# Three-layer network: linear recurrence, biased attention, and a gated mixed-branch expert layer

A Trainium2 kernel in raw Bass, and a series of changes to it. Each change is traced through the code, then its result is given.

The kernel records instructions for TensorE, VectorE, ScalarE and GpSimd in Python; an operation recorded with `do` increments a counter, its engine's own unless another is given, one recorded with `run` increments none, and a Token of a counter value is what another engine waits on. Weights stream through a six-slot ring that TensorE consumes in order, and `Banks` keeps for each of the eight PSUM banks the token of its last reader. In the third layer the recurrent branch handles KR = 4 column tiles with three pieces: `prepare` fills one of two units, `invert` inverts the triangular blocks level by level, and `finish` produces the output. `prepare` and `finish` are generators that `between()` advances inside `invert`. A further generator, `background`, issues the projections for attention, pooling and gates into the reserved bank `FILL` = 7, a few matmuls at a time through `fill`.

## The inputs

The reference program's inputs, by name, type and shape:

~~~text
x: float32 [1, 256, 1024]
c: float32 [1, 1024]
mod_w: float32 [2, 1024, 6144]
mod_b: float32 [2, 6144]
norm_mix: float32 [2, 1024]
norm_ffn: float32 [2, 1024]
lru_w_in: float32 [1, 1024, 2560]
lru_conv_w: float32 [1, 4, 1280]
lru_conv_b: float32 [1, 1280]
lru_w_gates: float32 [1, 5, 256, 512]
lru_b_gates: float32 [1, 2, 1280]
lru_lambda: float32 [1, 1280]
lru_w_out: float32 [1, 1280, 1024]
kv_mod_w: float32 [1024, 2048]
kv_mod_b: float32 [2048]
kv_norm: float32 [1024]
w_kv: float32 [1024, 1024]
attn_w_q: float32 [1, 1024, 1024]
attn_w_o: float32 [1, 1024, 1024]
rel_bias: float32 [8, 32]
ffn_w_gate: float32 [2, 1024, 2816]
ffn_w_up: float32 [2, 1024, 2816]
ffn_w_down: float32 [2, 2816, 1024]
final_norm: float32 [1024]
norm_mix_2: float32 [1, 1024]
w_in_2: float32 [1, 1024, 6272]
shift_prev_2: float32 [1, 1920]
shift_next_2: float32 [1, 1920]
rwkv_w0_2: float32 [1, 2, 512]
rwkv_w2_2: float32 [1, 2, 64, 512]
rwkv_a0_2: float32 [1, 2, 512]
rwkv_a2_2: float32 [1, 2, 64, 512]
rwkv_g2_2: float32 [1, 128, 512]
rwkv_k_k_2: float32 [1, 512]
rwkv_k_a_2: float32 [1, 512]
rwkv_r_k_2: float32 [1, 512]
rwkv_ln_w_2: float32 [1, 512]
rwkv_ln_b_2: float32 [1, 512]
vres_v0_2: float32 [0, 512]
vres_w1_2: float32 [0, 1024, 32]
vres_w2_2: float32 [0, 32, 512]
pool_w_2: float32 [1, 4, 128, 128]
pool_scale_2: float32 [1, 512]
q_norm_2: float32 [1, 64]
k_norm_2: float32 [1, 64]
w_branch_rwkv_2: float32 [1, 512, 1024]
w_branch_pool_2: float32 [1, 512, 1024]
w_branch_attn_2: float32 [1, 512, 1024]
w_out_2: float32 [1, 1024, 1024]
norm_ffn_2: float32 [1, 1024]
router_2: float32 [1, 1024, 16]
exp_gate_2: float32 [1, 16, 1024, 1024]
exp_up_2: float32 [1, 16, 1024, 1024]
exp_down_2: float32 [1, 16, 1024, 1024]
norm_final_2: float32 [1024]
~~~

## The kernel

This version passes the check below. Parts that the changes do not touch are left out, as marked.

~~~python
import contextlib
import math
import numpy as np
import concourse.bass as bass
from concourse import mybir
F32 = mybir.dt.float32
ALU = mybir.AluOpType
ACT = mybir.ActivationFunctionType
AX = mybir.AxisListType.X
P = 128
T = 256
NT = T // P
D = 1024
KD = D // P
LRU = 1280
KL = LRU // P
LRU_HEADS = 5
FF = 2816
KF = FF // P
HEADS, KV_HEADS, HD = 8, 4, 128
BUCKETS, MAX_DIST = 32, 128
NEG = -1e30
RW = 512
KR = RW // P
RWKV_COLS, POOL_W, ATT_COLS, GATE_COLS = 1920, 512, 768, 3072
WINDOWS = (2, 4, 8, 16)
EXPERTS, EFF, CAP = 16, 1024, 32
EPS = 1e-6
LN_EPS = 64e-5
SLOTS = 6
TPC = 16
FIRST, LAST = 4, 3
LEVELS = 7
def columns():
    sizes = [
        ("c", KD), ("mod_b", 112), ("norm_mix0", KD), ("norm_mix1", KD), ("norm_ffn0", KD), ("norm_ffn1", KD),
        ("kv_norm", KD), ("final_norm", KD), ("conv_w", 4 * KL), ("conv_b", KL), ("b_gates", 2 * KL),
        ("lambda", KL), ("norm_mix_2", KD), ("shift_prev", 15), ("shift_next", 15), ("w0", 2 * KR),
        ("a0", 2 * KR), ("k_k", KR), ("k_a", KR), ("r_k", KR), ("ln_w", KR), ("ln_b", KR), ("pool_scale", KR),
        ("q_norm", 1), ("k_norm", 1), ("norm_ffn_2", KD), ("norm_final", KD), ("rel_bias", HEADS),
        ("w2", RW), ("a2", RW), ("g2", RW), ("pool_w", 4 * P), ("router", KD * EXPERTS),
        ("eps", 1), ("ln_eps", 1), ("zero", 1), ("one", 1), ("iota", CAP),
        ("ident", P), ("ones", P), ("blk", P), ("pair", P), ("half", P),
        ("cos", T), ("sin", T), ("inv_cnt", 4 * T), ("onehot", 2 * T),
        ("strict", 2 * P), ("incl", 2 * P), ("level", LEVELS * P),
    ]
    at, out = 0, {}
    for name, n in sizes:
        out[name] = (at, n)
        at += n
    return out, at
COLS, NCOLS = columns()
SEGMENTS = [
    ("mods_0", 16 * KD), ("lru_in_mods_1_2", (20 + 32) * KD), ("lru_gates", LRU_HEADS * 8), ("lru_out", KD * KL),
    ("ffn0_gu_mods_3_6", (2 * KF + 64) * KD), ("ffn0_down", KD * KF), ("k", KV_HEADS * KD), ("v", KV_HEADS * KD),
    ("q", HEADS * KD), ("o", KD * HEADS), ("ffn1_gu", 2 * KF * KD), ("ffn1_down", KD * KF),
    ("in2_main", 25 * KD), ("gates", 24 * KD), ("branches", 24 * KR), ("out2", KD * KD), ("experts", EXPERTS * 3 * KD * KD),
]
def mod_steps(n, n_all, blocks):
    return blocks * KD * (n + 1) // n_all - blocks * KD * n // n_all
NTILES = sum(n for _, n in SEGMENTS)
NCHUNKS = NTILES // TPC
assert NTILES % TPC == 0
class Counter:
    def __init__(self, sem):
        self.sem, self.count = sem, 0
class Loop:
    def __init__(self, n):
        self.n, self.entry, self.per = n, {}, {}
class Token:
    def __init__(self, counter, value, loop):
        self.counter, self.value, self.loop = counter, value, loop
class Later:
    def __init__(self):
        self.tok = None
class Engine:
    def __init__(self, prog, name, counter):
        self.prog, self.name, self.c = prog, name, counter
        self.ops, self.seen = [], {}
    def wait(self, *toks):
        for t in toks:
# ... lines 82 to 86 left out
            if isinstance(t, Later):
                self.ops.append(("wait", t, self.prog.loop))
                continue
            key = (id(t.counter), id(t.loop))
            if self.seen.get(key, -1) < t.value:
                self.seen[key] = t.value
                self.ops.append(("wait", t, self.prog.loop))
    def do(self, fn, *toks, counter=None):
        self.wait(*toks)
        c = counter or self.c
        c.count += 1
        self.ops.append(("op", fn, c))
        return Token(c, c.count, self.prog.loop)
    def run(self, fn, *toks):
        self.wait(*toks)
        self.ops.append(("op", fn, None))
    def last(self):
        return Token(self.c, self.c.count, self.prog.loop) if self.c.count else None
    def emit(self, e, ops=None, i=None):
# ... lines 106 to 127 left out
class Program:
    def __init__(self, nc, ctx):
        self.nc, self.ctx, self.loop = nc, ctx, None
        self.counters = []
        self.pe, self.dve, self.act, self.pool = [
            Engine(self, n, self.counter(n)) for n in ("pe_done", "dve_done", "act_done", "pool_done")]
        self.engines = [self.pe, self.dve, self.act, self.pool]
    def counter(self, name):
        c = Counter(self.ctx.enter_context(self.nc.semaphore(name)))
        self.counters.append(c)
        return c
    def all_join(self):
        last = [e.last() for e in self.engines]
        for e in self.engines:
            e.wait(*last)
    @contextlib.contextmanager
    def repeat(self, n):
# ... lines 145 to 165 left out
    def __init__(self, banks):
        self.banks, self.reader, self.at, self.held = banks, [None] * len(banks), 0, set()
    def take(self, hold=False):
        while self.at in self.held:
            self.at = (self.at + 1) % len(self.banks)
        b = self.at
        self.at = (b + 1) % len(self.banks)
        if hold:
            self.held.add(b)
        return b, self.banks[b], self.reader[b]
    def release(self, b, reader):
        self.held.discard(b)
        self.reader[b] = reader
class Feed:
    def __init__(self, prog, ring):
        self.prog, self.ring = prog, ring
        self.filled = [prog.counter(f"filled{s}") for s in range(SLOTS)]
        self.freed = prog.counter("freed")
        self.tiles = 0
    def tile(self, n=1):
        k = self.tiles % TPC
        assert k + n <= TPC
        s = self.tiles // TPC % SLOTS
        if k == 0:
            c = self.filled[s]
            c.count += 16
            self.prog.pe.wait(Token(c, c.count, self.prog.loop))
        self.tiles += n
        return self.ring[:, (s * TPC + k) * P:(s * TPC + k + n) * P]
    def ends_chunk(self):
        return self.tiles % TPC == 0
class Arena:
    def __init__(self, t, n):
        self.t, self.n, self.at, self.high = t, n, 0, 0
    def take(self, n):
        a = self.t[:, self.at:self.at + n]
        self.at += n
        self.high = max(self.high, self.at)
        assert self.at <= self.n, (self.at, self.n)
        return a
def tiles(ap, n):
    return ap.rearrange("p (a b) -> p a b", b=n)
def build(nc, weights, packed, x_in, bias_scratch, out):
    with contextlib.ExitStack() as ctx:
        pr = Program(nc, ctx)
        PE, V, A, G = pr.pe, pr.dve, pr.act, pr.pool
        def sbuf(name, n):
            return ctx.enter_context(nc.sbuf_tensor(name, [P, n], F32))
# ... lines 214 to 223 left out
        NAR = (nc.sbuf_bytes_remaining // 4 - 64) if not callable(nc.sbuf_bytes_remaining) else nc.sbuf_bytes_remaining() // 4 - 64
        arena = Arena(sbuf("arena", NAR), NAR)
        banks = Banks([ctx.enter_context(nc.psum_tensor(f"bank{b}", [P, 512], F32)) for b in range(8)])
# ... lines 227 to 232 left out
        def col(name, j=0, n=1):
            a = COLS[name][0] + j
            return pk[:, a:a + n]
# ... lines 236 to 238 left out
        def mm(out, lhsT, rhs, start, stop, *toks, signal=False, weight=False):
            fn = lambda e, i: e.matmul(out(i) if callable(out) else out, lhsT, rhs(i) if callable(rhs) else rhs,
                                       start=start, stop=stop, skip_group_check=True)
            if weight and feed.ends_chunk():
                return PE.do(fn, *toks, counter=feed.freed)
            if signal:
                return PE.do(fn, *toks)
            PE.run(fn, *toks)
        def flip(out, in_, *toks, signal=True):
            n = in_.shape[0]
            fn = lambda e, i: e.transpose(out, in_, ident[0:n, 0:n])
            if signal:
                return PE.do(fn, *toks)
            PE.run(fn, *toks)
        def r(x, i):
            return x(i) if callable(x) else x
        def tt(eng, out, a, b, op, *toks):
            return eng.do(lambda e, i: e.tensor_tensor(r(out, i), r(a, i), r(b, i), op), *toks)
        def ts(eng, out, a, s1, s2, op0, op1, *toks):
            return eng.do(lambda e, i: e.tensor_scalar(r(out, i), r(a, i), r(s1, i), r(s2, i), op0, op1)
                          if s2 is not None else e.tensor_scalar(r(out, i), r(a, i), r(s1, i), None, op0), *toks)
        def stt(out, a, s, b, op0, op1, *toks):
            return V.do(lambda e, i: e.scalar_tensor_tensor(out=r(out, i), in0=r(a, i), scalar=r(s, i), in1=r(b, i),
                                                           op0=op0, op1=op1), *toks)
        def act(out, in_, f, *toks, **kw):
            return A.do(lambda e, i: e.activation(r(out, i), r(in_, i), f, **{k: r(v, i) for k, v in kw.items()}), *toks)
        def copy(eng, out, in_, *toks):
            if eng is A:
                return act(out, in_, ACT.Copy, *toks)
            if callable(out) or callable(in_):
                return eng.do(lambda e, i: e.tensor_scalar(r(out, i), r(in_, i), 1.0, None, ALU.mult), *toks)
            return eng.do(lambda e, i: e.tensor_copy(out, in_), *toks)
        def recip(out, in_, *toks):
            return V.do(lambda e, i: e.reciprocal(r(out, i), r(in_, i)), *toks)
        def sigmoid(out, in_, *toks, half_bias=None):
            kw = {"scale": 0.5}
            if half_bias is not None:
                kw["bias"] = half_bias
            t = act(out, in_, ACT.Tanh, *toks, **kw)
            return ts(V, out, out, 0.5, 0.5, ALU.mult, ALU.add, t)
        def linear(n_tiles, kt, rhs, ready, read):
            for n in range(n_tiles):
                b, bank, before = banks.take()
                for k in range(kt):
                    w = feed.tile()
                    t = mm(bank[:, 0:T], w, rhs(k), k == 0, k == kt - 1, before if k == 0 else None, ready(k),
                           signal=k == kt - 1, weight=True)
                banks.reader[b] = read(n, bank[:, 0:T], t)
            return t
        def linear_steps(n_tiles, kt, rhs, ready, read, b):
            for n in range(n_tiles):
                for k in range(kt):
                    t = mm(banks.banks[b][:, 0:T], feed.tile(), rhs(k), k == 0, k == kt - 1, banks.reader[b] if k == 0 else None,
                           ready(k), signal=k == kt - 1, weight=True)
                    if k == kt - 1:
                        banks.reader[b] = read(n, banks.banks[b][:, 0:T], t)
                    yield
        def squares(*toks):
            b, bank, before = banks.take(hold=True)
            for k in range(KD):
                q = act(hT[:, k, :], xT[:, k, :], ACT.Square, *toks) if k % 2 else \
                    tt(V, hT[:, k, :], xT[:, k, :], xT[:, k, :], ALU.mult, *toks)
                t = mm(bank[:, 0:T], ones, hT[:, k, :], k == 0, k == KD - 1, before, q, signal=k == KD - 1)
            return b, t
        def inv_sqrt(buf, src, scale, eps, eps_col, n, *toks):
            y, z, w = buf[:, 0:n], buf[:, n:2 * n], buf[:, 2 * n:3 * n]
            t0 = ts(V, z, src, scale, eps, ALU.mult, ALU.add, *toks)
# ... lines 306 to 310 left out
            return tt(V, y, y, w, ALU.mult, t)
        def modulated(dst, g_name, shift, scale, sums):
            b, t = sums
            tg = stt(gain[:, :], scale, 1.0, col(g_name, 0, KD), ALU.add, ALU.mult, PE.last()) if scale is not None else \
# ... lines 315 to 327 left out
            def add_square():
                n, q = pending.pop(0)
                return mm(sbank[:, 0:T], ones, hT[:, n, :], n == 0, n == KD - 1, s_before, q, signal=True)
            def read(n, ps, t):
                g = gate if isinstance(gate, float) else gate[:, n:n + 1]
                t = t_new = stt(xT[:, n, :], ps, g, xT[:, n, :], ALU.mult, ALU.add, t)
                pending.append((n, act(hT[:, n, :], xT[:, n, :], ACT.Square, t)))
                if n:
                    add_square()
                return t_new
            linear(KD, kt, rhs, ready, read)
            return sb_, add_square()
        def swiglu(h, ready, gate, fill=None):
# ... lines 341 to 344 left out
            for f in range(KF):
                bg, gbank, g_before = banks.take()
                bu, ubank, u_before = banks.take()
                for bank, before in ((gbank, g_before), (ubank, u_before)):
                    for k in range(KD):
                        w = feed.tile()
# ... lines 351 to 364 left out
        def staggered(n, *stages):
            for i in range(n + max(o for o, _ in stages)):
                for o, f in stages:
                    if 0 <= i - o < n:
                        f(i - o)
# ... lines 370 to 380 left out
        t_silu = copy(V, tiles(silu32[:, :], 32), wide, t)
        PE.wait(t_silu)
        def mod_blocks(*blocks):
            for b in blocks:
                bk, bank, before = banks.take(hold=True)
                for k in range(KD):
                    for j in range(4):
                        w = feed.tile(4)
# ... lines 389 to 399 left out
                banks.reader[bk] = tt(V, pick(mod[:, 16 * b:16 * b + 16]), cols, pick(col("mod_b", 16 * b, 16)), ALU.add, t1)
                V.wait(V.last())
                yield
        def steps(gen, n):
            for _ in range(n):
                next(gen)
        steps(mod_blocks(0), KD)
        def mods(layer, j):
            return mod[:, layer * 48 + j * KD:layer * 48 + (j + 1) * KD]
        arena.at = 0
        y_br = arena.take(KL * T)
        XW = T + 3
# ... lines 412 to 479 left out
        pr.all_join()
        def ffn(layer, sums, fill=None):
            h = modulated(hT, f"norm_ffn{layer}", mods(layer, 3), mods(layer, 4), sums)
            sums = swiglu(hT, h, mods(layer, 5), fill)
            pr.all_join()
            return sums
# ... lines 486 to 488 left out
        KT = tiles(arena.take(KV_HEADS * T), T)
        VV = tiles(arena.take(NT * KV_HEADS * HD), KV_HEADS * HD)
        QT = tiles(arena.take(HEADS * T), T)
        OT = tiles(arena.take(HEADS * T), T)
        HB = [tiles(arena.take(HEADS * T), T) for _ in range(NT)]
# ... lines 494 to 497 left out
        banks.reader[b] = copy(A, brow, bank[0:HEADS, :], t)
        A.wait(A.last())
        s_bias_w.count = 16
        A.ops.append(("op16", lambda e, i: e.dma_start(bias_scratch, brow), s_bias_w))
# ... lines 502 to 518 left out
        for k in range(KD):
            w = feed.tile(4)
# ... lines 521 to 528 left out
        SC = HD ** -0.5
        NBUF = 4
# ... lines 531 to 543 left out
        def to_keys(i):
# ... lines 545 to 550 left out
            for kt in range(m + 1):
                t1 = flip(bank[:, kt * P:(kt + 1) * P], pb[:, kt * P:(kt + 1) * P], t, before)
            p_free[i] = t1
            t_pt[i] = banks.reader[b] = copy(A, pt[:, 0:nk], bank[:, 0:nk], t1, pt_free.get(i - NBUF))
# ... lines 555 to 568 left out
        h = modulated(hT, "norm_mix_2", None, None, squares(t))
        arena.at = 0
        yaT = arena.take(KR * T)
        ybT = arena.take(KR * T)
        ycT = arena.take(KR * T)
        keep = arena.at
        arena.at = KR * T
        raw = arena.take(15 * T)
        TW = T + 2
        stage = [arena.t[:, arena.n - (2 - j) * TW:arena.n - (1 - j) * TW] for j in range(2)]
        mid = arena.take(15)
        t_z = G.do(lambda e, i: e.memset(stage[0], 0.0))
        t_z = G.do(lambda e, i: e.memset(stage[1], 0.0))
        t = tt(V, mid, col("shift_prev", 0, 15), col("shift_next", 0, 15), ALU.add)
        t_mid = ts(V, mid, mid, -1.0, 1.0, ALU.mult, ALU.add, t)
        st_free = [t_z, t_z]
        def shift_read(n, ps, t):
            st = stage[n % 2]
            t1 = copy(A, st[:, 1:T + 1], ps, t, st_free[n % 2])
            o = raw[:, n * T:(n + 1) * T]
# ... lines 589 to 593 left out
        pr.all_join()
        rT, kT_, vT = raw[:, 0:KR * T], raw[:, KR * T:2 * KR * T], raw[:, 2 * KR * T:3 * KR * T]
        wd, ad, gd = [raw[:, (12 + j) * T:(13 + j) * T] for j in range(3)]
        half0 = arena.take(4 * KR)
        omk = arena.take(KR)
        ts(V, half0, col("w0", 0, 4 * KR), 0.5, None, ALU.mult, None)
        ts(V, omk, col("k_a", 0, KR), -1.0, 1.0, ALU.mult, ALU.add)
        act(wd, wd, ACT.Tanh)
        t_gd = sigmoid(gd, gd)
        pr.all_join()
        class Unit:
            def __init__(self):
                self.QR = [arena.take(2 * NT * P) for _ in range(2)]
                self.BT = [arena.take(T) for _ in range(2)]
                self.CT = [arena.take(T) for _ in range(2)]
                self.BCtok = arena.take(4 * P)
                self.Btok, self.Ctok = self.BCtok[:, 0:2 * P], self.BCtok[:, 2 * P:4 * P]
                self.psc = [arena.take(1) for _ in range(2)]
                self.ksum, self.vs = arena.take(T), arena.take(T)
                self.XT = [arena.take(4 * P) for _ in range(2)]
                self.MB = [arena.take(4 * P) for _ in range(2)]
        units = [Unit(), Unit()]
        LTb, Bm, Xb, Tb, LCb, MCb = [[arena.take(4 * P) for _ in range(2)] for _ in range(6)]
        Rb, Ub = arena.take(2 * P), arena.take(2 * P)
        sbd = [arena.take(P) for _ in range(2)]
        kk, sq, w_, a_, f_, u_, inv_, iw_ = [arena.take(T) for _ in range(8)]
        ym, y2, bo = [arena.take(T) for _ in range(3)]
        zero = col("zero").to_broadcast([P, P])
        strict, incl = tiles(col("strict", 0, 2 * P), P), tiles(col("incl", 0, 2 * P), P)
        level = tiles(col("level", 0, LEVELS * P), P)
        id4 = ident.unsqueeze(1).to_broadcast([P, 4, P])
        v4 = lambda ap: ap.rearrange("p (d h n) -> p d h n", d=2, h=2)
        B = banks.banks
        tail_done = [None] * KR
        att_ = arena.take(6 * T)
        att = tiles(att_, T)
        PW = 16 + T
        zb = tiles(arena.take(4 * PW), PW)
        t_zb0 = G.do(lambda e, i: e.memset(zb[:, :, :], 0.0))
        gates = [arena.take(T), mod_rows[:, 0:T], mod_rows[:, T:2 * T], silu32[:, :], stage[0][:, 0:T], stage[1][:, 0:T]]
        n_early = len(gates)
        assert arena.at <= arena.n - 2 * TW
        for j in range(24 - n_early):
            gates.append(arena.t[:, keep + j * T:keep + (j + 1) * T])
        keep += (24 - n_early) * T
        t_att, t_zb, t_gates = [], [], []
        FILL = 7
        banks.held.add(FILL)
        def keep_token(toks, t):
            toks.append(t)
            return t
        def background():
            src, ready = (lambda k: hT[:, k, :]), (lambda k: h[k])
            yield from linear_steps(6, KD, src, ready, lambda n, ps, t: keep_token(t_att, copy(A, att[:, n, :], ps, t)), FILL)
            yield from linear_steps(4, KD, src, ready, lambda n, ps, t: keep_token(t_zb, copy(A, zb[:, n, 8:8 + T], ps, t, t_zb0)), FILL)
            yield from linear_steps(24, KD, src, ready, lambda n, ps, t: keep_token(t_gates, act(gates[n], ps, ACT.Tanh, t, scale=0.5)), FILL)
        filler = background()
        left = [(10 + n_early) * KD]
        def fill(n):
            for _ in range(min(n, left[0])):
                next(filler)
                left[0] -= 1
        def tile(s, d):
            return s if d == 0 else 1 - s
        def bank(b):
            return B[b], banks.reader[b]
        def prepare(ct, un):
            sl = slice(ct * T, (ct + 1) * T)
            k_, r_, v_ = kT_[:, sl], rT[:, sl], vT[:, sl]
            if ct >= 1:
                A.wait(units[(ct - 1) % 2].t_ops)
            if ct >= 2:
                for e in (V, A):
                    e.wait(tail_done[ct - 2])
            t = ts(V, kk, k_, col("k_k", ct), None, ALU.mult, None)
            t_sq = tt(V, sq, kk, kk, ALU.mult, t)
            b6, before = bank(6)
            for m in range(NT):
                t = flip(b6[:, m * P:(m + 1) * P], v_[:, m * P:(m + 1) * P], before)
            un.t_vs = banks.reader[6] = copy(A, un.vs, b6[:, 0:T], t)
            w2, a2 = col("w2", ct * P, P), col("a2", ct * P, P)
            yield
            b6, before = bank(6)
            t = mm(b6[:, 0:T], blk, sq, True, True, t_sq, before, signal=True)
            t = banks.reader[6] = ts(V, sq, b6[:, 0:T], 1e-24, None, ALU.max, None, t)
            t = act(sq, sq, ACT.Sqrt, t)
            t = recip(sq, sq, t)
            t_kk = tt(V, kk, kk, sq, ALU.mult, t)
            un.t_ops = []
            for d in range(2):
                lo = 64 * d
                yield
                b6, before = bank(6)
                mm(b6[:, 0:T], w2[lo:lo + 64, :], wd[lo:lo + 64, :], True, True, before)
                t = mm(b6[:, T:2 * T], a2[lo:lo + 64, :], ad[lo:lo + 64, :], True, True, signal=True)
                t_a = act(w_, b6[:, 0:T], ACT.Tanh, t, *un.t_ops, scale=0.5, bias=half0[:, d * KR + ct:d * KR + ct + 1])
                t, t_a = t_a, act(a_, b6[:, T:2 * T], ACT.Tanh, scale=0.5, bias=half0[:, (2 + d) * KR + ct:(2 + d) * KR + ct + 1])
                banks.reader[6] = t_a
                t = ts(V, w_, w_, 0.5, 0.5, ALU.mult, ALU.add, t)
                t_w = act(w_, w_, ACT.Exp, t, scale=-math.exp(-0.5))
                t_a = ts(V, a_, a_, 0.5, 0.5, ALU.mult, ALU.add, t_a)
                t = ts(V, u_, a_, col("k_a", ct), omk[:, ct:ct + 1], ALU.mult, ALU.add, t_a)
                t_kd = tt(V, u_, u_, k_, ALU.mult, t)
                if d == 0:
                    t_ks = copy(V, un.ksum, u_, t_kd)
                else:
                    t_ks = tt(V, un.ksum, un.ksum, u_, ALU.add, t_kd, t_ks)
                yield
                for m in range(NT):
                    ws, fs = w_[:, m * P:(m + 1) * P], f_[:, m * P:(m + 1) * P]
                    if d:
                        ws, fs = ws[:, ::-1], fs[:, ::-1]
                    t = V.do(lambda e, i, ws=ws, fs=fs: e.tensor_tensor_scan(fs, ws, zero, 1.0, ALU.mult, ALU.add), t_w)
                t_inv = recip(inv_, f_, t)
                t_iw = recip(iw_, w_, t_w)
                yield
                mid_ = [m * P + (63 if d == 0 else 64) for m in range(NT)]
                first, second = (0, 1) if d == 0 else (1, 0)
                end = first * P + (P - 1 if d == 0 else 0)
                t = tt(V, un.psc[d], f_[:, end:end + 1], inv_[:, mid_[first]:mid_[first] + 1], ALU.mult, t_inv)
                un.t_ps = tt(V, un.psc[d], un.psc[d], f_[:, mid_[second]:mid_[second] + 1], ALU.mult, t)
                last = []
                for m in range(NT):
                    ms = slice(m * P, (m + 1) * P)
# ... lines 718 to 720 left out
                    t1 = stt(q, f_[:, ms], im, kk[:, ms], ALU.mult, ALU.mult, t_kk)
                    t2 = stt(un.BT[d][:, ms], inv_[:, ms], fm, kk[:, ms], ALU.mult, ALU.mult)
                    last.append(stt(un.CT[d][:, ms], inv_[:, ms], fm, u_[:, ms], ALU.mult, ALU.mult))
                    last.append(tt(V, q, q, iw_[:, ms], ALU.mult, t1, t_iw))
                    last.append(tt(V, un.BT[d][:, ms], un.BT[d][:, ms], a_[:, ms], ALU.mult, t2))
                    if m == 0:
                        yield
                un.t_ops.append(last[-1])
            yield
            b6, before = bank(6)
            for j, src in enumerate((un.BT, un.CT)):
                for d in range(2):
                    m = tile(0, d)
                    t = flip(b6[:, (2 * j + d) * P:(2 * j + d + 1) * P], src[d][:, m * P:(m + 1) * P], *un.t_ops, before)
            un.t_tok = banks.reader[6] = copy(A, un.BCtok, b6[:, :], t)
        def gram(bb, un, left, s, hh, *toks):
            for d in range(2):
                m = tile(s, d)
                t = mm(bb[:, 2 * d * P:2 * (d + 1) * P], left[d][64 * hh:64 * hh + 64, m * P:(m + 1) * P],
                       un.QR[d][64 * hh:64 * hh + 64, 2 * m * P:2 * (m + 1) * P], True, True, *toks, signal=True)
            return t, bb[:, :].rearrange("p (d c n) -> p d c n", d=2, c=2)
        def finish(ct, un):
            sl = slice(ct * T, (ct + 1) * T)
            first_y = [None, None]
            t_s = t_yy = None
            for s in range(2):
                for hh in range(2):
                    bb, before = bank(4 + hh)
                    t, both = gram(bb, un, un.CT, s, hh, before)
                    t1 = tt(V, v4(LCb[s])[:, :, hh, :], both[:, :, 0, :], strict, ALU.mult, t)
                    t_c = banks.reader[4 + hh] = tt(V, v4(MCb[s])[:, :, hh, :], both[:, :, 1, :], incl, ALU.mult)
                yield
            for s in range(2):
                bR, before = bank(4)
                for d in range(2):
# ... lines 756 to 759 left out
                    for hh in range(2):
                        t = mm(o[:, 64 * hh:64 * hh + 64], LCb[s][:, (2 * d + hh) * P:(2 * d + hh + 1) * P],
                               un.vs[:, m * P + 64 * hh:m * P + 64 * hh + 64], not s, True, before, t_c, un.t_vs, signal=True)
                t_R = banks.reader[4] = copy(V, Rb, bR[:, 0:2 * P], t)
                yield
# ... lines 765 to 781 left out
                for d in range(2):
# ... lines 783 to 787 left out
                    for hh in range(2):
# ... lines 789 to 791 left out
                        t = mm(oh, un.vs[:, m * P + 64 * hh:m * P + 64 * hh + 64], MCb[s][:, q], False, True, signal=True)
                    y = yaT[:, ct * T + m * P:ct * T + (m + 1) * P]
                    if s == 0:
                        first_y[m] = banks.reader[4 + d] = copy(V, y, o, t)
                    else:
                        t_yy = banks.reader[4 + d] = tt(V, y, o, y, ALU.add, t, first_y[m])
                yield
            yv = yaT[:, sl]
            t_bo = stt(bo, un.ksum, col("r_k", ct), rT[:, sl], ALU.mult, ALU.mult)
            bb, before = bank(4)
            t = mm(bb[:, 0:T], blk, yv, True, True, t_yy, before, signal=True)
            t_m = banks.reader[4] = stt(ym, bb[:, 0:T], -1.0 / 64, yv, ALU.mult, ALU.add, t)
            t = tt(V, y2, ym, ym, ALU.mult, t_m)
            yield
            bb, before = bank(4)
            bb2, before2 = bank(5)
            t = mm(bb[:, 0:T], blk, y2, True, True, t, before, signal=True)
            t2 = mm(bb2[:, 0:T], blk, bo, True, True, t_bo, before2, signal=True)
            t_bo = banks.reader[5] = tt(V, bo, bb2[:, 0:T], vT[:, sl], ALU.mult, t2)
            t = banks.reader[4] = inv_sqrt(rstd, bb[:, 0:T], 1.0 / 64, LN_EPS, "ln_eps", T, t)
            t = tt(V, ym, ym, rstd[:, 0:T], ALU.mult, t)
            t = ts(V, ym, ym, col("ln_w", ct), col("ln_b", ct), ALU.mult, ALU.add, t)
            t = tt(V, ym, ym, bo, ALU.add, t, t_bo)
            yield
            bb, before = bank(5)
            t1 = mm(bb[:, 0:T], col("g2", ct * P, P), gd, True, True, before, signal=True)
            t = banks.reader[5] = tt(V, yv, ym, bb[:, 0:T], ALU.mult, t, t1)
            tail_done[ct] = [PE.last(), t]
        def invert(un, others):
            def between():
                fill(1)
                for g in others:
                    if next(g, self_) is not self_:
                        return
            self_ = object()
            t_lt, t_x, t_xt, t_bm = [None] * 2, [None] * 2, [None] * 2, [None] * 2
            for s in range(2):
                for hh in range(2):
                    b = 2 * s + hh
                    bb, before = bank(b)
                    t, both = gram(bb, un, un.BT, s, hh, before, *un.t_ops)
                    tt(V, v4(LTb[s])[:, :, hh, :], both[:, :, 0, :], strict, ALU.mult, t)
                    t_lt[s] = banks.reader[b] = tt(V, v4(un.MB[s])[:, :, hh, :], both[:, :, 1, :], incl, ALU.mult)
            def blocks_of(lv, s, *toks):
                mk = level[:, lv, :].unsqueeze(1).to_broadcast([P, 4, P])
                return tt(G, tiles(Bm[s], P), tiles(LTb[s], P), mk, ALU.mult, *toks)
            for s in range(2):
                t_bm[s] = blocks_of(0, s, t_lt[s], PE.last())
            for lv in range(LEVELS):
                if lv == 0:
                    for s in range(2):
                        t_xt[s] = tt(V, tiles(un.XT[s], P), id4, tiles(Bm[s], P), ALU.subtract, t_bm[s])
                        t_bm[s] = blocks_of(1, s, t_xt[s])
                else:
                    for s in range(2):
                        bb, before = bank(2 * s)
                        for q in range(4):
                            c = slice(q * P, (q + 1) * P)
                            t = mm(bb[:, c], Bm[s][:, c], Xb[s][:, c], True, True, t_bm[s], t_x[s], before, signal=q == 3)
                        t_x[s] = banks.reader[2 * s] = copy(A, Tb[s], bb[:, :], t)
                        if lv < LEVELS - 1:
                            t_bm[s] = blocks_of(lv + 1, s, t)
                    between()
                    for s in range(2):
                        bb, before = bank(2 * s + 1)
                        for q in range(4):
                            c = slice(q * P, (q + 1) * P)
                            t = mm(bb[:, c], Tb[s][:, c], un.XT[s][:, c], True, True, t_x[s], t_xt[s], before, signal=q == 3)
                        t_xt[s] = banks.reader[2 * s + 1] = tt(V, un.XT[s], un.XT[s], bb[:, :], ALU.subtract, t)
                    between()
                if lv < LEVELS - 1:
                    for s in range(2):
                        bb, before = bank(2 * s)
                        for q in range(4):
                            c = slice(q * P, (q + 1) * P)
                            t = flip(bb[:, c], un.XT[s][:, c], t_xt[s], before)
                        t_x[s] = banks.reader[2 * s] = copy(A, Xb[s], bb[:, :], t)
                    between()
            un.t_x = t_xt
            for g in others:
                for _ in g:
                    pass
        for _ in prepare(0, units[0]):
            fill(FIRST)
        tail = iter(())
        for ct in range(KR):
            un = units[ct % 2]
            ahead = prepare(ct + 1, units[(ct + 1) % 2]) if ct + 1 < KR else iter(())
            invert(un, [tail, ahead])
            tail = finish(ct, un)
        for _ in tail:
            fill(LAST)
        fill(left[0])
        pr.all_join()
        left[0] = (24 - n_early) * KD
        arena.at = keep
        asq, arot = arena.take(5 * T), arena.take(5 * T)
        arstd = arena.take(3 * 5 * T)
        kz = [[arena.take(T) for _ in range(2)] for _ in range(2)]
        vtok = arena.take(NT * P)
        qk_gain = arena.take(2)
        ts(V, qk_gain[:, 0:1], col("q_norm"), 64 ** -0.5, None, ALU.mult, None)
        copy(V, qk_gain[:, 1:2], col("k_norm"))
        t_kz0 = [G.do(lambda e, i, z=kz[g][hh]: e.memset(z, 0.0)) for g in range(2) for hh in range(2)]
        t_s = [tt(V, asq[:, n * T:(n + 1) * T], att[:, n, :], att[:, n, :], ALU.mult, t_att[n]) for n in range(5)]
        stat_banks = []
        for n in range(5):
            if n % 2 == 0:
                b, bank, before = banks.take(hold=True)
                stat_banks.append((b, bank))
            t = mm(bank[:, n % 2 * T:(n % 2 + 1) * T], blk, asq[:, n * T:(n + 1) * T], True, True, t_s[n], before, signal=True)
            if n % 2 or n == 4:
                c0, c1 = n // 2 * 2 * T, (n + 1) * T
                t = ts(V, arstd[:, 5 * T + c0:5 * T + c1], bank[:, 0:c1 - c0], 1.0 / 64, EPS, ALU.mult, ALU.add, t)
                banks.release(b, t)
        fill(16)
        y, z, w = arstd[:, 0:5 * T], arstd[:, 5 * T:10 * T], arstd[:, 10 * T:15 * T]
        t = act(y, z, ACT.Ln, t)
        t = act(y, y, ACT.Exp, t, scale=-0.5)
        t = tt(V, w, y, y, ALU.mult, t)
        t = tt(V, w, w, z, ALU.mult, t)
        t = ts(V, w, w, -0.5, 1.5, ALU.mult, ALU.add, t)
        t = tt(V, y, y, w, ALU.mult, t)
        t1 = stt(att_[:, 0:4 * T], att_[:, 0:4 * T], qk_gain[:, 0:1], y[:, 0:4 * T], ALU.mult, ALU.mult, t)
        t1 = stt(att[:, 4, :], att[:, 4, :], qk_gain[:, 1:2], y[:, 4 * T:5 * T], ALU.mult, ALU.mult, t)
        for n in range(5):
            b, bank, before = banks.take()
            t = mm(bank[:, 0:T], col("pair", 0, P), att[:, n, :], True, True, t1, before, signal=True)
            banks.reader[b] = tt(V, arot[:, n * T:(n + 1) * T], bank[:, 0:T], col("sin", 0, T), ALU.mult, t)
        fill(12)
        t_rot = V.last()
        t = tt(V, tiles(att_[:, 0:5 * T], T), tiles(att_[:, 0:5 * T], T), col("cos", 0, T).unsqueeze(1).to_broadcast([P, 5, T]),
               ALU.mult, t_rot)
# ... lines 925 to 931 left out
        t_kz = banks.reader[b] = copy(V, kz[1][0][0:64, :], bank[0:64, 0:T])
        fill(4)
        b, bank, before = banks.take()
        for m in range(NT):
# ... lines 936 to 957 left out
        def scores2(i):
            hd, m = items[i]
            b, bank, before = banks.take()
            t = mm(bank[:, 0:T], att[:, hd // 2, m * P:(m + 1) * P], kz[hd // 4][hd % 2], True, True, t_kz, before, signal=True)
            pb, st = pbuf[i % NBUF], stat[i % NBUF]
            t = V.do(lambda e, i: e.tensor_reduce(st[:, 0:1], bank[:, 0:T], AX, ALU.max, negate=True), t, p_free.get(i - NBUF))
            t_exp[i] = banks.reader[b] = act(pb, bank[:, 0:T], ACT.Exp, t, bias=st[:, 0:1], accum_out=st[:, 1:2])
# ... lines 965 to 974 left out
        def values2(i):
            hd, m = items[i]
            g, lo, pt = hd // 4, 64 * (hd % 2), ptb[i % NBUF]
            b, bank, before = banks.take()
            o = bank[lo:lo + 64, 0:P]
            for kt in range(NT):
                t = mm(o, vtok[:, kt * P + 64 * g:kt * P + 64 * g + 64], pt[:, kt * P:(kt + 1) * P], kt == 0, kt == NT - 1,
                       t_pt[i], t_vt, before, signal=True)
            pt_free[i] = t
            at_ = hd // 2 * T + m * P
            banks.reader[b] = copy(V, ycT[lo:lo + 64, at_:at_ + P], o, t)
        staggered(len(items), (0, scores2), (0, lambda i: fill(4)), (2, to_keys2), (2, lambda i: fill(4)), (3, values2))
        fill(left[0])
        banks.release(FILL, banks.reader[FILL])
        for g in range(4):
            b, bank, before = banks.take()
            t1 = mm(bank[:, 0:T], col("pool_w", g * P, P), pooled[:, g, :], True, True, t_pooled[g], before, signal=True)
            banks.reader[b] = act(ybT[:, g * T:(g + 1) * T], bank[:, 0:T], ACT.Copy, t1, scale=col("pool_scale", g))
        pr.all_join()
        arena.at = keep
        mg = tiles(arena.take(KD * T), T)
        part = [arena.take(T) for _ in range(2)]
        part_free = [None, None]
        m_done = []
        for n in range(KD):
            for bi, src in enumerate((yaT, ybT, ycT)):
                gate = gates[3 * n + bi]
                def branch_read(_, ps, t):
                    if bi == 0:
                        return stt(mg[:, n, :], gate, 1.0, ps, ALU.add, ALU.mult, t)
                    p = part[bi - 1]
                    t1 = stt(p, gate, 1.0, ps, ALU.add, ALU.mult, t, part_free[bi - 1])
                    part_free[bi - 1] = tt(V, mg[:, n, :], mg[:, n, :], p, ALU.add, t1)
                    return t1
                linear(1, KR, lambda k: src[:, k * T:(k + 1) * T], lambda k: None, branch_read)
            m_done.append(V.last())
        sums = linear_residual(KD, lambda k: mg[:, k, :], lambda k: m_done[k], 0.5)
        pr.all_join()
        h = modulated(hT, "norm_ffn_2", None, None, sums)
        arena.at = 0
        htok = tiles(arena.take(NT * D), D)
        sel = arena.take(NT * EXPERTS * CAP)
# ... lines 1017 to 1022 left out
        wk = arena.take(T)[0:EXPERTS, :]
        mk = arena.take(T)[0:EXPERTS, :]
        ps_ = arena.take(T)[0:EXPERTS, :]
        m8 = arena.take(8)[0:EXPERTS, :]
        post = arena.take(NT * EXPERTS)
        for m in range(NT):
            for q in range(2):
                b, bank, before = banks.take()
                for c in range(4):
                    t = flip(bank[:, c * P:(c + 1) * P], hT[:, 4 * q + c, m * P:(m + 1) * P], before, h[-1])
                banks.reader[b] = copy(A, htok[:, m, q * 512:(q + 1) * 512], bank[:, :], t)
        t_ht = A.last()
        for m in range(NT):
            b, bank, before = banks.take()
# ... lines 1037 to 1083 left out
        QW = D // 4
# ... lines 1085 to 1088 left out
        with pr.repeat(EXPERTS):
# ... lines 1090 to 1095 left out
            def quarters(bank, lhs, ready, before):
                for k in range(KD):
                    for j in range(4):
                        w = feed.tile(2)
                        t = mm(bank[32 * j:32 * j + 32, 0:QW], lhs(k), w, k == 0, k == KD - 1, ready, before if (k, j) == (0, 0) else None,
                               signal=(k, j) == (KD - 1, 3), weight=True)
                return t
# ... lines 1103 to 1137 left out
        def _(sp):
            sp.dma_start(pk[:, :], packed).then_inc(s_in.sem, 16)
            sp.dma_start(xin, x_in.rearrange("(m p) d -> p m d", p=P)).then_inc(s_x.sem, 16)
            def fill(c, s):
                sp.dma_start(ring[:, s * TPC * P:(s + 1) * TPC * P], weights[c]).then_inc(feed.filled[s].sem, 16)
            for s in range(SLOTS):
# ... lines 1144 to 1156 left out
        def _(e):
            PE.emit(e)
        @block.vector
        def _(e):
            V.emit(e)
        @block.scalar
        def _(e):
            A.emit(e)
        @block.gpsimd
        def _(e):
            G.emit(e)
def bucket_of(dist):
    dist = np.maximum(dist, 0)
    d = np.maximum(dist, 1).astype(np.float32)
    half = BUCKETS // 2
    large = half + (np.log(d / np.float32(half)) / np.float32(math.log(MAX_DIST / half)) * np.float32(BUCKETS - half)).astype(np.int32)
    return np.where(dist < half, dist, np.minimum(large, BUCKETS - 1))
def constants():
# ... lines 1175 to 1183 left out
    c["iota"] = np.tile(np.arange(CAP, dtype=np.float32), (P, 1))
# ... lines 1185 to 1198 left out
    c["inv_cnt"] = np.tile(np.concatenate(rows).astype(np.float32), (P, 1))
# ... lines 1200 to 1206 left out
def pack_columns(x):
    pk = np.zeros((P, NCOLS), np.float32)
    def put(name, a, at=0):
        s = COLS[name][0] + at
        pk[:a.shape[0], s:s + a.shape[1]] = a
    def vec(name, v, at=0):
        put(name, np.asarray(v).reshape(-1, P).T, at)
# ... lines 1214 to 1225 left out
    for n in ("q_norm", "k_norm"):
        put(n, np.tile(x[f"{n}_2"].reshape(-1, 1), (2, 1)))
# ... lines 1228 to 1239 left out
    def grid(w):
        k, n = w.shape
        return w.reshape(k // P, P, n // P, P).transpose(0, 2, 1, 3)
    def put(a):
        nonlocal at
        a = a.reshape(-1, P, P) if a.ndim > 3 else a
        out[at:at + len(a)] = a
        at += len(a)
    def by_n(w):
        put(grid(w).transpose(1, 0, 2, 3))
    mods = [grid(x["mod_w"][0]), grid(x["mod_w"][1]), grid(x["kv_mod_w"])]
    mods = np.concatenate(mods, 1)
    def mod_blocks(*bs):
        for b in bs:
            for k in range(KD):
                put(mods[k, 16 * b:16 * b + 16])
                yield
    def steps(gen, n):
        for _ in range(n):
            next(gen)
# ... lines 1260 to 1268 left out
    def ffn(l):
        gate, up = grid(x["ffn_w_gate"][l]), grid(x["ffn_w_up"][l])
        for f in range(KF):
            put(gate[:, f])
            put(up[:, f])
            if l == 0:
                steps(later, mod_steps(f, KF, 4))
        by_n(x["ffn_w_down"][l])
# ... lines 1277 to 1300 left out
def kernel(**inputs):
# ... lines 1302 to 1306 left out
    aps = {n: nc.dram_tensor(n, a.shape, F32, kind="ExternalInput").ap() for n, a in arrays.items()}
    scratch = nc.dram_tensor("bias_by_distance", (HEADS, 2 * T), F32, kind="Internal").ap()
    out = nc.dram_tensor("out", (1, T, D), F32, kind="ExternalOutput").ap()
# ... lines 1310 to 1312 left out
~~~

## The check

Each version is built for the chip and then run in the instruction-level simulator with its race detector on. The run must end, and the outputs must be finite and agree with the reference within bounds. A version can fail by a data race (a PSUM bank conflict among them), a semaphore race, a deadlock, NaN or inf, wrong values, a read of memory that it has not written, or a refusal by the build. The simulator fills memory that was never written with NaN and refuses most reads of bytes that still belong to an earlier tile.

## Change 1, to the kernel above

~~~diff
--- before.py
+++ after.py
@@ -683,12 +683,13 @@
             for d in range(2):
                 lo = 64 * d
                 yield
-                b6, before = bank(6)
-                mm(b6[:, 0:T], w2[lo:lo + 64, :], wd[lo:lo + 64, :], True, True, before)
-                t = mm(b6[:, T:2 * T], a2[lo:lo + 64, :], ad[lo:lo + 64, :], True, True, signal=True)
-                t_a = act(w_, b6[:, 0:T], ACT.Tanh, t, *un.t_ops, scale=0.5, bias=half0[:, d * KR + ct:d * KR + ct + 1])
-                t, t_a = t_a, act(a_, b6[:, T:2 * T], ACT.Tanh, scale=0.5, bias=half0[:, (2 + d) * KR + ct:(2 + d) * KR + ct + 1])
-                banks.reader[6] = t_a
+                (bw, before), (ba, before_a) = bank(6), bank(7)
+                t = mm(bw[:, 0:T], w2[lo:lo + 64, :], wd[lo:lo + 64, :], True, True, before, signal=True)
+                t_a = mm(ba[:, 0:T], a2[lo:lo + 64, :], ad[lo:lo + 64, :], True, True, before_a, signal=True)
+                t = act(w_, bw[:, 0:T], ACT.Tanh, t, *un.t_ops, scale=0.5, bias=half0[:, d * KR + ct:d * KR + ct + 1])
+                banks.reader[6] = t
+                t_a = act(a_, ba[:, 0:T], ACT.Tanh, t_a, scale=0.5, bias=half0[:, (2 + d) * KR + ct:(2 + d) * KR + ct + 1])
+                banks.reader[7] = t_a
                 t = ts(V, w_, w_, 0.5, 0.5, ALU.mult, ALU.add, t)
                 t_w = act(w_, w_, ACT.Exp, t, scale=-math.exp(-0.5))
                 t_a = ts(V, a_, a_, 0.5, 0.5, ALU.mult, ALU.add, t_a)
@@ -727,12 +728,12 @@
                         yield
                 un.t_ops.append(last[-1])
             yield
-            b6, before = bank(6)
-            for j, src in enumerate((un.BT, un.CT)):
+            for j, (src, dst) in enumerate(((un.BT, un.Btok), (un.CT, un.Ctok))):
+                bb, before = bank(6 + j)
                 for d in range(2):
                     m = tile(0, d)
-                    t = flip(b6[:, (2 * j + d) * P:(2 * j + d + 1) * P], src[d][:, m * P:(m + 1) * P], *un.t_ops, before)
-            un.t_tok = banks.reader[6] = copy(A, un.BCtok, b6[:, :], t)
+                    t = flip(bb[:, d * P:(d + 1) * P], src[d][:, m * P:(m + 1) * P], *un.t_ops, before)
+                un.t_tok = banks.reader[6 + j] = copy(A, dst, bb[:, 0:2 * P], t)
         def gram(bb, un, left, s, hh, *toks):
             for d in range(2):
                 m = tile(s, d)
@@ -819,7 +820,6 @@
             tail_done[ct] = [PE.last(), t]
         def invert(un, others):
             def between():
-                fill(1)
                 for g in others:
                     if next(g, self_) is not self_:
                         return
~~~

The change moves part of the work of prepare (the a2 matmul and the un.CT transposes) from bank 6 to bank 7 and removes fill(1) from between(). Two things are to be checked: whether no linear_steps accumulation group is open in bank FILL when prepare writes bank 7, and whether un.t_tok, now set by two copies, covers both un.Btok and un.Ctok for their readers.

`linear_steps`, called with kt = KD, starts a group at `k == 0`, stops it at `k == kt - 1` and yields after each matmul, so bank 7 has no open group when a multiple of KD = 8 steps has been issued. In `for _ in prepare(0, units[0])` each yield brings `fill(FIRST)`, 4 steps. The printed yields put 2 before the d = 0 matmuls, 6 before the d = 1 matmuls and 10 before the transposes: 8, 24 and 40 steps, all multiples of 8. Later `prepare` calls are driven from `invert`, where `between()` no longer fills, so the count stays at 40; `fill(LAST)` follows the last of them. `before_a` and `banks.reader[b] if k == 0` make each user wait for the other's ScalarE read. No group is open.

`copy(A, dst, bb[:, 0:2 * P], t)` writes `un.Btok` for j = 0, then `un.Ctok` for j = 1, each adding one to `act_done`. `un.t_tok` keeps the second count, which is reached only after the first copy's increment as well. The targets are columns 0:2P and 2P:4P of `un.BCtok`, the placement that `(2 * j + d) * P` gave. Both buffers are covered.

Verdict: it passes the check.

Result: the version passed the check.

## Change 2, to the kernel above

~~~diff
--- before.py
+++ after.py
@@ -29,7 +29,8 @@
 LN_EPS = 64e-5
 SLOTS = 6
 TPC = 16
-FIRST, LAST = 4, 3
+FIRST, LAST = 3, 2
+START, EVERY = 6, 3
 LEVELS = 7
 def columns():
     sizes = [
@@ -819,11 +820,12 @@
             tail_done[ct] = [PE.last(), t]
         def invert(un, others):
             def between():
-                fill(1)
-                for g in others:
-                    if next(g, self_) is not self_:
-                        return
-            self_ = object()
+                slot[0] += 1
+                if slot[0] % EVERY == 0:
+                    fill(1)
+                while others and next(others[0], ended) is ended:
+                    others.pop(0)
+            ended, slot = object(), [0]
             t_lt, t_x, t_xt, t_bm = [None] * 2, [None] * 2, [None] * 2, [None] * 2
             for s in range(2):
                 for hh in range(2):
@@ -837,6 +839,7 @@
                 return tt(G, tiles(Bm[s], P), tiles(LTb[s], P), mk, ALU.mult, *toks)
             for s in range(2):
                 t_bm[s] = blocks_of(0, s, t_lt[s], PE.last())
+            fill(START)
             for lv in range(LEVELS):
                 if lv == 0:
                     for s in range(2):
@@ -851,14 +854,15 @@
                         t_x[s] = banks.reader[2 * s] = copy(A, Tb[s], bb[:, :], t)
                         if lv < LEVELS - 1:
                             t_bm[s] = blocks_of(lv + 1, s, t)
-                    between()
+                        between()
                     for s in range(2):
                         bb, before = bank(2 * s + 1)
                         for q in range(4):
                             c = slice(q * P, (q + 1) * P)
                             t = mm(bb[:, c], Tb[s][:, c], un.XT[s][:, c], True, True, t_x[s], t_xt[s], before, signal=q == 3)
                         t_xt[s] = banks.reader[2 * s + 1] = tt(V, un.XT[s], un.XT[s], bb[:, :], ALU.subtract, t)
-                    between()
+                        if s == 0 or lv % 2:
+                            between()
                 if lv < LEVELS - 1:
                     for s in range(2):
                         bb, before = bank(2 * s)
@@ -868,9 +872,8 @@
                         t_x[s] = banks.reader[2 * s] = copy(A, Xb[s], bb[:, :], t)
                     between()
             un.t_x = t_xt
-            for g in others:
-                for _ in g:
-                    pass
+            while others:
+                between()
         for _ in prepare(0, units[0]):
             fill(FIRST)
         tail = iter(())
@@ -894,6 +897,7 @@
         copy(V, qk_gain[:, 1:2], col("k_norm"))
         t_kz0 = [G.do(lambda e, i, z=kz[g][hh]: e.memset(z, 0.0)) for g in range(2) for hh in range(2)]
         t_s = [tt(V, asq[:, n * T:(n + 1) * T], att[:, n, :], att[:, n, :], ALU.mult, t_att[n]) for n in range(5)]
+        fill(12)
         stat_banks = []
         for n in range(5):
             if n % 2 == 0:
@@ -904,7 +908,7 @@
                 c0, c1 = n // 2 * 2 * T, (n + 1) * T
                 t = ts(V, arstd[:, 5 * T + c0:5 * T + c1], bank[:, 0:c1 - c0], 1.0 / 64, EPS, ALU.mult, ALU.add, t)
                 banks.release(b, t)
-        fill(16)
+        fill(12)
         y, z, w = arstd[:, 0:5 * T], arstd[:, 5 * T:10 * T], arstd[:, 10 * T:15 * T]
         t = act(y, z, ACT.Ln, t)
         t = act(y, y, ACT.Exp, t, scale=-0.5)
~~~

The change reschedules the filler with new fill counts and START/EVERY pacing, rewrites between(), and calls it inside the per-s loops of invert. Two things are to be checked: whether finish is exhausted and its tail_done entry set before prepare refills the same unit, and whether steps issued between the two s halves leave Bm, Tb, un.XT and banks 0 to 3 untouched.

`invert(un, [tail, ahead])` passes finish(ct - 1) and prepare(ct + 1), which share one unit. `between()` calls `next(others[0], ended)` and pops only when that generator has ended, so prepare's body does not begin while finish has steps left. The last line of finish sets `tail_done[ct] = [PE.last(), t]`; prepare's `e.wait(tail_done[ct - 2])` on V and A therefore finds real tokens before it writes `un.vs`, `un.psc` or `un.BT`. The closing `while others: between()` runs both to their end.

Between the s halves, prepare uses bank 6, the printed accesses of finish use banks 4 and 5, and `fill` uses bank 7, while `invert` uses banks `2 * s` and `2 * s + 1`, that is 0 to 3. prepare writes its own scratch and fields of the other unit; finish writes, among others, `LCb`, `MCb`, `Rb`, `ym` and `yaT`. `Bm` and `Tb` are separate arena takes, and `un.XT` belongs to the current unit. `t` and `before` are locals of `invert`, and `blocks_of(lv + 1, s, t)` is issued ahead of `between()`. The halves stay independent, and `fill(left[0])` still completes the 128 early steps.

Verdict: it passes the check.

Result: the version passed the check.

## Change 3, on top of change 2

~~~diff
--- before.py
+++ after.py
@@ -834,17 +834,13 @@
                     t, both = gram(bb, un, un.BT, s, hh, before, *un.t_ops)
                     tt(V, v4(LTb[s])[:, :, hh, :], both[:, :, 0, :], strict, ALU.mult, t)
                     t_lt[s] = banks.reader[b] = tt(V, v4(un.MB[s])[:, :, hh, :], both[:, :, 1, :], incl, ALU.mult)
-            def blocks_of(lv, s, *toks):
+            for lv in range(LEVELS):
                 mk = level[:, lv, :].unsqueeze(1).to_broadcast([P, 4, P])
-                return tt(G, tiles(Bm[s], P), tiles(LTb[s], P), mk, ALU.mult, *toks)
-            for s in range(2):
-                t_bm[s] = blocks_of(0, s, t_lt[s], PE.last())
-            fill(START)
-            for lv in range(LEVELS):
+                for s in range(2):
+                    t_bm[s] = tt(G, tiles(Bm[s], P), tiles(LTb[s], P), mk, ALU.mult, t_lt[s], PE.last())
                 if lv == 0:
                     for s in range(2):
                         t_xt[s] = tt(V, tiles(un.XT[s], P), id4, tiles(Bm[s], P), ALU.subtract, t_bm[s])
-                        t_bm[s] = blocks_of(1, s, t_xt[s])
                 else:
                     for s in range(2):
                         bb, before = bank(2 * s)
@@ -852,9 +848,7 @@
                             c = slice(q * P, (q + 1) * P)
                             t = mm(bb[:, c], Bm[s][:, c], Xb[s][:, c], True, True, t_bm[s], t_x[s], before, signal=q == 3)
                         t_x[s] = banks.reader[2 * s] = copy(A, Tb[s], bb[:, :], t)
-                        if lv < LEVELS - 1:
-                            t_bm[s] = blocks_of(lv + 1, s, t)
-                        between()
+                    between()
                     for s in range(2):
                         bb, before = bank(2 * s + 1)
                         for q in range(4):
~~~

The change computes Bm for both s at the top of each level, waiting on t_lt[s] and PE.last(), drops fill(START), and calls between() once after the Tb copies. Two things are to be checked: whether the level 1 write of Bm[s] is ordered after the subtraction that reads Bm[s] into un.XT[s], and whether every early background step is still issued before t_att is used.

At level 0 VectorE reads `Bm[s]` in the subtraction that returns `t_xt[s]`. The same level then issues `flip(bb[:, c], un.XT[s][:, c], t_xt[s], before)` for both s; flip signals by default, so each one adds to `pe_done` after TensorE has waited for `t_xt[s]`. At the top of level 1, `PE.last()` is a count that includes all eight flips, and GpSimd waits for it before it writes `Bm[s]`. The order is subtraction, flip, write, so the level 1 write comes after the read. At later levels the readers of `Bm[s]` are the matmuls into bank `2 * s`, whose `signal=q == 3` increments lie below the next level's `PE.last()` in the same way.

`left` starts at (10 + 6) * 8 = 128 steps. Without `fill(START)` and with fewer `between()` calls, fewer of them are issued inside `invert`, but `fill(left[0])` after the tail loop issues the rest before `t_s` is built. `t_att` receives its six tokens within the first 6 * 8 = 48 steps, so `t_att[n]` exists for n = 0 to 4. Both places hold.

Verdict: it passes the check.

Result: the version passed the check.

## Change 4, to the kernel above

~~~diff
--- before.py
+++ after.py
@@ -575,7 +575,7 @@
         arena.at = KR * T
         raw = arena.take(15 * T)
         TW = T + 2
-        stage = [arena.t[:, arena.n - (2 - j) * TW:arena.n - (1 - j) * TW] for j in range(2)]
+        stage = [arena.take(TW) for _ in range(2)]
         mid = arena.take(15)
         t_z = G.do(lambda e, i: e.memset(stage[0], 0.0))
         t_z = G.do(lambda e, i: e.memset(stage[1], 0.0))
@@ -632,7 +632,6 @@
         t_zb0 = G.do(lambda e, i: e.memset(zb[:, :, :], 0.0))
         gates = [arena.take(T), mod_rows[:, 0:T], mod_rows[:, T:2 * T], silu32[:, :], stage[0][:, 0:T], stage[1][:, 0:T]]
         n_early = len(gates)
-        assert arena.at <= arena.n - 2 * TW
         for j in range(24 - n_early):
             gates.append(arena.t[:, keep + j * T:keep + (j + 1) * T])
         keep += (24 - n_early) * T
@@ -1004,7 +1003,7 @@
                         return stt(mg[:, n, :], gate, 1.0, ps, ALU.add, ALU.mult, t)
                     p = part[bi - 1]
                     t1 = stt(p, gate, 1.0, ps, ALU.add, ALU.mult, t, part_free[bi - 1])
-                    part_free[bi - 1] = tt(V, mg[:, n, :], mg[:, n, :], p, ALU.add, t1)
+                    part_free[bi - 1] = tt(G if bi == 1 else V, mg[:, n, :], mg[:, n, :], p, ALU.add, t1, G.last())
                     return t1
                 linear(1, KR, lambda k: src[:, k * T:(k + 1) * T], lambda k: None, branch_read)
             m_done.append(V.last())
~~~

The change allocates stage with arena.take after raw instead of at the arena's end, drops the related assert, and moves the bi == 1 addition into mg to G. Two things are to be checked: whether every mg and part access is ordered across V, G and PE, and whether the stage columns reused as gates[4] and gates[5] stay disjoint from the later gates placed from keep.

For bi == 1, VectorE writes `p` and returns `t1`; GpSimd adds into `mg[:, n, :]` after `t1`, a count that also covers VectorE's earlier bi == 0 write. The next write of `part[0]` waits for that addition through `part_free[0]`. The bi == 2 addition on VectorE waits for `G.last()`, and TensorE waits for `m_done`, that addition's token. The mg and part accesses are ordered.

`arena.at = KR * T` is 1024 and `raw` takes 15 * 256 = 3840 columns, so `stage` now starts at 4864. `gates[4]` is columns 4864:5120, and with TW = 258 `gates[5]` is 5122:5378. `keep` is 3 * 1024 = 3072, and gate 6 + j is placed at 3072 + 256 * j. For j = 7 this is 4864:5120, so `gates[13]` is exactly `gates[4]`; `gates[14]` and `gates[15]` cover `gates[5]`.

The first six gates are filled before `pr.all_join()`, the other 18 after it, so the later Tanh results replace both early gates without a race. In the merge, n = 1 reads `gates[4]` for bi = 1 and `gates[5]` for bi = 2. Its branches are scaled by other columns' gates, and the output is finite but wrong.

Verdict: it gives wrong values.

Result: the version gave wrong values.

~~~text
output 0 (1, 256, 1024): relative error 3.057e-01 (under 2e-2 is asked for); farthest at (0, 191, 687): -1.1909843683242798 for 3.9726362228393555
~~~
